# A change to a kernel

A Trainium2 kernel in raw Bass. Each change is traced through the code before it is run; then its result is given, and at the end why.

## The inputs

From the reference program:

~~~python
D_MODEL = 1024
BATCH = 1
SEQ = 1024
DEPTH = 1
CHUNK = 64
HEAD_DIM = 64
HEAD_UNIT = D_MODEL // (4 * HEAD_DIM)
SB_HEADS = HEAD_UNIT
DIFF_HEADS = HEAD_UNIT
CA_HEADS = HEAD_UNIT
SB_WIDTH = SB_HEADS * HEAD_DIM
DIFF_WIDTH = DIFF_HEADS * 2 * HEAD_DIM
CA_WIDTH = CA_HEADS * HEAD_DIM
MIX_WIDTH = SB_WIDTH + DIFF_WIDTH + CA_WIDTH
QKV_WIDTH = 3 * MIX_WIDTH
Q_BLOCK = 128
CA_LEFT_CHUNKS = 8
CA_BAND = (CA_LEFT_CHUNKS + 1) * CHUNK
CA_REL_CLIP = 128
T5_BUCKETS = 32
T5_MAX_DIST = 256
N_GROUPS = 4
EXPERTS_PER_GROUP = 8
N_EXPERTS = N_GROUPS * EXPERTS_PER_GROUP
TOP_K_INNER = 2
D_EXPERT = 512
MOE_BLOCK = 128
EPS = 1e-6
kernel_name = "hybrid_sb_diff_chunk_hmoe"
_drawn_inputs = setup_inputs
def setup_inputs(seed: int = 0) -> dict:
    key = jax.random.key(seed)
    ks = jax.random.split(key, 20)
    f32 = jnp.float32
    def nrm(k, shape, scale):
        return jax.random.normal(k, shape, f32) * scale
    return {
        'x': nrm(ks[0], (BATCH, SEQ, D_MODEL), 1.0),
        't5_bias': nrm(ks[1], (T5_BUCKETS, DIFF_HEADS), 0.1),
        'attn_norm': 1.0 + nrm(ks[2], (DEPTH, D_MODEL), 0.02),
        'w_in': nrm(ks[3], (DEPTH, D_MODEL, QKV_WIDTH), D_MODEL ** -0.5),
        'diff_qk_norm': 1.0 + nrm(ks[4], (DEPTH, 2, HEAD_DIM), 0.02),
        'diff_lambda': nrm(ks[5], (DEPTH, 4, HEAD_DIM), 0.1),
        'diff_subln': 1.0 + nrm(ks[6], (DEPTH, 2 * HEAD_DIM), 0.02),
        'ca_qk_norm': 1.0 + nrm(ks[7], (DEPTH, 2, HEAD_DIM), 0.02),
        'ca_rel_bias': nrm(ks[8], (DEPTH, 2 * CA_REL_CLIP + 1, CA_HEADS), 0.1),
        'w_out': nrm(ks[9], (DEPTH, MIX_WIDTH, D_MODEL), MIX_WIDTH ** -0.5),
        'ffn_norm': 1.0 + nrm(ks[10], (DEPTH, D_MODEL), 0.02),
        'router_group_w': nrm(ks[11], (DEPTH, D_MODEL, N_GROUPS), D_MODEL ** -0.5),
        'router_group_b': nrm(ks[12], (DEPTH, N_GROUPS), 0.01),
        'router_expert_w': nrm(ks[13], (DEPTH, D_MODEL, N_EXPERTS), D_MODEL ** -0.5),
        'router_expert_b': nrm(ks[14], (DEPTH, N_EXPERTS), 0.01),
        'expert_w_gate': nrm(ks[15], (DEPTH, N_EXPERTS, D_MODEL, D_EXPERT), D_MODEL ** -0.5),
        'expert_w_up': nrm(ks[16], (DEPTH, N_EXPERTS, D_MODEL, D_EXPERT), D_MODEL ** -0.5),
        'expert_w_down': nrm(ks[17], (DEPTH, N_EXPERTS, D_EXPERT, D_MODEL), D_EXPERT ** -0.5),
    }
def setup_inputs(seed=0):
    import zlib
    import numpy as np
    out = dict(_drawn_inputs(seed))
    spreads = {}
    factors = {'ca_qk_norm': 8.0,
     'ca_rel_bias': 20.58,
     'router_group_b': 12.213,
     'router_expert_b': 15.423,
     'diff_subln': 3.133,
     'ffn_norm': 3.533}
    for name, (base, spread) in spreads.items():
        noise = np.random.default_rng([zlib.crc32(name.encode()), seed]).standard_normal(out[name].shape)
        drawn = base * np.exp(spread * noise) if base else spread * noise
        out[name] = __import__('jax').numpy.asarray(drawn.astype(out[name].dtype))
    for name, factor in factors.items():
        out[name] = (out[name] * factor).astype(out[name].dtype)
    return out
~~~

## The kernel

This version passes the check below. Parts that the changes do not touch are left out, as marked.

~~~python
import math
from contextlib import ExitStack
import numpy as np
import concourse.bass as bass
from concourse import mybir
ALU = mybir.AluOpType
ACT = mybir.ActivationFunctionType
AX = mybir.AxisListType
F32 = mybir.dt.float32
BF16 = mybir.dt.bfloat16
I32 = mybir.dt.int32
U32 = mybir.dt.uint32
P = 128
BANK = 512
EPS = 1e-6
# ... lines 16 to 24 left out
def t5_runs(lo, hi):
    half = T5_BUCKETS // 2
    exact = half // 2
    runs = []
    for rel in range(lo, hi):
# ... lines 30 to 32 left out
        else:
            b = exact + int(np.float32(np.log(np.float32(n / exact))) / np.float32(math.log(T5_MAX_DIST / exact))
                            * np.float32(half - exact))
            b = min(b, half - 1)
        b += half if rel > 0 else 0
# ... lines 38 to 42 left out
def hybrid_block(nc, x, t5_bias, attn_norm, w_in, diff_qk_norm, diff_lambda, diff_subln, ca_qk_norm,
                 ca_rel_bias, w_out, ffn_norm, group_w, group_b, expert_w, expert_b, w_gate, w_up, w_down, out):
    _, S, D = x.shape
    QKV = w_in.shape[2]
    NE, _, DE = w_gate.shape[1:]
    NG = group_w.shape[2]
    EG = NE // NG
    T = S // P
    KD = D // P
    KE = DE // P
    CH = QKV // BANK
    NR = NG + NE
    NB = NE + TOP * S // P
    SBW = D // 4
# ... lines 57 to 68 left out
    f_rows = nc.dram_tensor("f_rows", [S, D], F32).ap()
    y_rows = nc.dram_tensor("y_rows", [TOP * S, D], F32).ap()
    with ExitStack() as ctx:
# ... lines 72 to 75 left out
        arena = sb("arena", [P, 49152])
# ... lines 77 to 87 left out
        x_all = part(16384, T, D)
        aT = part(24576, KD, S)
        merged = part(24576, T, D)
        w_in_ring = part(32768, 2, KD, BANK)
        a_buf = part(40960, 2, D)
        norm_junk = part(43008, D)
# ... lines 94 to 101 left out
        pt_sb = part(38912, 2, BANK)
        work = part(40960, 6, S)
        squares = part(47104, 2, T, P)
        w_out_sb = part(0, KD, D)
        h2 = part(32768, T, D)
        m_stage = part(22528, 2, D)
        mT = part(40960, 2, KD, P)
        f_buf = part(43008, 2, D)
        fT = part(45056, KD, P)
        out_junk = part(46080, D)
        gu_ring = part(0, 2, KD, 2 * DE)
        gu_first = part(8192, KD, 2 * DE)
        dn_ring = part(2 * KD * 2 * DE, 3, KE, D)
        xg = part(40960, D)
# ... lines 116 to 119 left out
        y_sb = part(44544, D)
# ... lines 121 to 128 left out
        logits = part(47616, T, NR)
        y_tiles = part(0, T, TOP, D)
        ident = sb("ident", [P, P])
        attn_gain = sb("attn_gain", [P, D])
# ... lines 133 to 138 left out
        mhalf = sb("mhalf", [P, 2 * T * 2])
        ss = sb("ss", [P, T])
        ms = sb("ms", [P, T])
        rstd = sb("rstd", [P, T])
# ... lines 143 to 154 left out
        w_r = sb("w_r", [P, KD, NR])
        b_r = sb("b_r", [P, NR])
# ... lines 157 to 199 left out
        psum = ctx.enter_context(nc.psum_tensor("psum", [P, 8, BANK], F32))
# ... lines 201 to 218 left out
        def attention_sems(kind):
            names = ["squared", "qk_ms_ready", "qk_rstd_ready", "staged", "q_tp", "k_tp", "qT_ready",
# ... lines 221 to 233 left out
        SBS, DFS, CAS = attention_sems("sb"), attention_sems("df"), attention_sems("ca")
        s_wout = sem("s_wout"); s_x_again = sem("s_x_again")
        c_stage = sem("c_stage"); c_tp = sem("c_tp"); c_mT_act = sem("c_mT_act"); c_mT_dve = sem("c_mT_dve")
        c_acc = sem("c_acc"); c_h2 = sem("c_h2"); c_sq = sem("c_sq"); c_ms = sem("c_ms"); c_rstd = sem("c_rstd")
        c_f = sem("c_f"); c_fsaved = sem("c_fsaved"); c_ftp = sem("c_ftp")
        c_fT_act = sem("c_fT_act"); c_fT_dve = sem("c_fT_dve"); c_lg = sem("c_lg"); c_logits = sem("c_logits")
# ... lines 240 to 250 left out
        class Plan:
            def __init__(self, kind, s, q, k, v, o, pairs):
                self.kind, self.s, self.q, self.k, self.v, self.o, self.pairs = kind, s, q, k, v, o, pairs
# ... lines 254 to 268 left out
        CA = Plan("ca", CAS, CA_Q, CA_K, CA_V, CA_O, CA_PAIRS)
        def cols(first, p, width=P, step=P):
            return bass.ds(p * step + first, width)
        def wait_alone(eng, semaphore, value):
            eng.wait_ge(semaphore, value)
            eng.sem_inc(s_waits_met, 1)
# ... lines 275 to 281 left out
        def _(sp):
            for i in range(4):
                sp.dma_start(x_all[:, i, :], x_rows[i * P:(i + 1) * P, :]).then_inc(s_x[i], 16)
            sp.dma_start(attn_gain[:, :], attn_norm.to_broadcast([P, D])).then_inc(s_gain, 16)
# ... lines 286 to 289 left out
            for j in range(2):
                sp.dma_start(w_in_ring[:, j, :, :], w_in_tiles[:, :, j * BANK:(j + 1) * BANK]).then_inc(w_landed[j], 16)
            with sp.Fori(1, CH // 2) as i:
                for j in range(2):
                    sp.wait_ge(acc_ready, i * 2 * T + (j - 1) * T)
                    sp.dma_start(w_in_ring[:, j, :, :], w_in_tiles[:, :, bass.ds(i * 2 * BANK + j * BANK, BANK)]) \
                        .then_inc(w_landed[j], 16)
            def bias_loads(a, line, width, tiles):
                with sp.Fori(0, a.pairs) as p:
                    sp.wait_ge(a.s["z_read"], p * a.units + 2)
                    for m in range(tiles):
                        src = bass.AP(line.tensor, (p * tiles + m) * line.shape[1], [[1, P], [1, width]])
                        sp.dma_start(bias_tiles[:, m, 0:width], src).then_inc(a.s["bias_landed"], 16)
            sp.wait_ge(n_a, T)
            sp.dma_start(attn_gain[:, :], ffn_norm.to_broadcast([P, D])).then_inc(s_gain, 16)
            sp.wait_ge(s_lines_out, 32)
            sp.wait_ge(acc_act, 2 + CH * T // 2)
            sp.wait_ge(acc_dve, 2 + CH * T // 2)
            bias_loads(DF, t5_line, S, 1)
            sp.wait_ge(DFS["merged_ready"], DF_PAIRS * DF.results)
            bias_loads(CA, ca_line, CA_W, 2)
            sp.wait_ge(CAS["o_read"], 2 + CA.pairs * CA.results)
            sp.wait_ge(CAS["staged"], 2 * (CA.pairs + 1))
            sp.dma_start(w_out_sb, w_out[0].rearrange("(k p) n -> p k n", p=P)).then_inc(s_wout, 16)
            for j in range(2):
                half = T // 2 * P
                sp.dma_start(h2[:, j * (T // 2):(j + 1) * (T // 2), :],
                             x_rows[j * half:(j + 1) * half, :].rearrange("(t p) d -> p t d", p=P)).then_inc(s_x_again, 16)
            sp.dma_start(gu_first[:, :, 0:DE], w_gate[0, 0].rearrange("(k p) n -> p k n", p=P)).then_inc(gate_landed, 16)
# ... lines 319 to 325 stand in the diff
                slot = (b + 1) % 2
                sp.wait_ge(xg_landed, b * 16 + 16)
                wait_alone(sp, u_ready, b)
                sp.wait_ge(gate_landed, b * 16)
                sp.dma_start(gu_ring[:, slot, :, 0:DE], w_gate[0, e, :, :].rearrange("(k p) n -> p k n", p=P)) \
                    .then_inc(gate_landed, 16)
                sp.wait_ge(up_landed, b * 16)
                sp.dma_start(gu_ring[:, slot, :, DE:2 * DE], w_up[0, e, :, :].rearrange("(k p) n -> p k n", p=P)) \
                    .then_inc(up_landed, 16)
                sp.wait_ge(y_ready, b * 2)
                sp.wait_ge(down_landed, b * 16)
                sp.dma_start(dn_ring[:, b % 3, :, :], w_down[0, e, :, :].rearrange("(k p) n -> p k n", p=P)) \
                    .then_inc(down_landed, 16)
            sp.wait_ge(y_stored, last_b * 16 + 16)
            sp.wait_ge(y_ready, last_b * 2 + 6)
            y_t = y_rows.rearrange("(t c p) d -> p t c d", p=P, c=TOP)
            for i in range(4):
                sp.dma_start(y_tiles[:, i, :, :], y_t[:, i, :, :]).then_inc(s_y[i], 16)
            for i in range(4):
                sp.wait_ge(s_y[i], 48)
                sp.dma_start(y_tiles[:, 4 + i, :, :], y_t[:, 4 + i, :, :]).then_inc(s_y[i], 16)
            out_t = out[0].rearrange("(t p) d -> t p d", p=P)
            for t in range(T):
                sp.wait_ge(f_out, t + 1)
                sp.dma_start(out_t[t], h2[:, t, :]).then_inc(out_stored, 16)
            sp.wait_ge(out_stored, 16 * T)
        @block.tensor
        def _(pe):
# ... lines 354 to 359 stand in the diff
            def transpose_tile(src, first_bank):
                for k in range(KD):
                    last = pe.transpose(psum[:, first_bank + k // 4, (k % 4) * P:(k % 4 + 1) * P],
                                        src[:, k * P:(k + 1) * P], ident[:, :])
                return last
            with pe.Fori(0, T // 2) as i:
                for j in range(2):
                    pe.wait_ge(n_a, i * 2 + (j + 1))
                    pe.wait_ge(n_aT_act, i * 2 + (j + 1))
                    pe.wait_ge(n_aT_dve, i * 2 + (j + 1))
                    transpose_tile(a_buf[:, j, :], 2 * j).then_inc(n_tp, 1)
            with pe.Fori(0, CH // 2) as i:
                for j in range(2):
                    pe.wait_ge(w_landed[j], i * 16 + 16)
                    for t in range(T):
                        pe.wait_ge(n_aT_act, 2 + t + 1)
# ... lines 376 to 381 left out
            def transpose_qk(a, p):
                pe.wait_ge(a.s["staged"], p * 2 + 2)
# ... lines 384 to 391 left out
            def logits_of(a, p, u):
# ... lines 393 to 396 left out
                for c in range(0, n * P, BANK):
                    w = min(BANK, n * P - c)
                    last = pe.matmul(psum[:, 2 * m + c // BANK, 0:w], qT[rows, t * P:(t + 1) * P],
# ... lines 400 to 426 left out
            with pe.Fori(0, SB.pairs) as p:
# ... lines 428 to 434 left out
            pe.wait_ge(SBS["o_read"], 2 + SB.pairs * SB.results)
            with pe.Fori(0, DF.pairs) as p:
# ... lines 437 to 442 left out
                        logits_of(DF, p, 2 * s + 1)
                    if s >= 2:
                        result_of(DF, p, s - 2)
            pe.wait_ge(DFS["merged_ready"], DF.pairs * DF.results)
            with pe.Fori(0, CA.pairs) as p:
                transpose_qk(CA, p)
                for s in range(CA.units + 2):
                    if s >= 2:
                        transpose_weights(CA, p, s - 2, work[:, (s - 2) % 4, :])
                    if s < CA.units:
                        logits_of(CA, p, s)
                    if s >= 2:
                        result_of(CA, p, s - 2)
            pe.wait_ge(CAS["o_read"], 2 + CA.pairs * CA.results)
            def merged_tile(i, j):
# ... lines 458 to 477 stand in the diff
                for k in range(KD):
# ... lines 479 to 490 stand in the diff
            for t in range(T - 1):
                later = T - 1 - t
                rhs = bass.AP(hot_sum[:, t, :].tensor, t * NE, [[T * NE, P], [0, later], [1, NE]])
                pe.matmul(ranks[:, t + 1:T, :], ones_b[:, :], rhs, start=(t == 0), stop=False, skip_group_check=True)
            pe.matmul(ranks, tri[:, :], hot_sum[:, :, :], start=False, stop=True, skip_group_check=True)
            for t in range(T):
                last = pe.matmul(psum[:, 1, 0:NE], ones_b[:, :], hot_sum[:, t, :], start=(t == 0), stop=(t == T - 1))
            last.then_inc(r_counted, 1)
            pe.wait_ge(r_vals, 1)
            n = 0
            for t in range(T):
                for c in range(TOP):
                    last = pe.matmul(psum[:, 2, 0:3 * NB], pos_hot[:, c, t, :],
                                     blk_vals[:, c, t, :, :].rearrange("p a b -> p (a b)"),
                                     start=(n == 0), stop=(n == TOP * T - 1))
# ... lines 506 to 528 left out
            def down(b, slot):
# ... lines 530 to 533 left out
                for n in range(2):
                    for k in range(KE):
                        last = pe.matmul(psum[:, 2 + n, :], hT[:, k, :], dn_ring[:, slot, k, n * BANK:(n + 1) * BANK],
# ... lines 537 to 543 left out
            with pe.Fori(1, last_b + 1) as b:
# ... lines 545 to 551 left out
        def _(act):
            act.sem_inc(n_aT_act, 2)
            act.sem_inc(n_sq, 1)
            act.sem_inc(c_sq, 1)
            act.sem_inc(acc_act, 2)
            for a in (SB, DF, CA):
                act.sem_inc(a.s["pt_sb0"], 1)
            act.sem_inc(SBS["o_read"], 2)
            act.sem_inc(c_mT_act, 1)
            act.sem_inc(y_act, 1)
# ... lines 562 to 568 left out
            for half in range(2):
                for n, gain in enumerate((diff_qk_norm, ca_qk_norm)):
                    act.dma_start(qk_gain[HEAD * half:HEAD * (half + 1), 2 * n:2 * n + 2],
# ... lines 572 to 574 left out
            act.dma_start(w_r[:, :, NG:NR], expert_w[0].rearrange("(k p) n -> p k n", p=P)).then_inc(s_const, 16)
            act.dma_start(b_r[:, 0:NG], group_b.to_broadcast([P, NG])).then_inc(s_const, 16)
            act.dma_start(b_r[:, NG:NR], expert_b.to_broadcast([P, NE])).then_inc(s_const, 16)
            def copy_half(dst, src, done):
                act.copy(dst, src).then_inc(done, 1)
            with act.Fori(0, T // 4) as i:
                for j in range(4):
                    act.wait_ge(s_x[j], i * 16 + 16)
                    act.wait_ge(n_sq, i * 4 + (j + 1))
                    act.activation(norm_junk, x_all[:, bass.ds(i * 4 + j, 1), :].rearrange("p a b -> p (a b)"), ACT.Square,
                                   accum_out=ss[:, bass.ds(i * 4 + j, 1)]).then_inc(n_sq, 1)
            with act.Fori(0, T // 2) as i:
                for j in range(2):
                    act.wait_ge(n_tp, i * 2 + (j + 1))
                    act.copy(aT[:, 0:4, bass.ds(i * 2 * P + j * P, P)],
# ... lines 590 to 595 left out
            with act.Fori(0, CH) as i:
                for t in range(0, T, 2):
                    act.wait_ge(acc_ready, i * T + (t + 1))
                    act.copy(proj[:, t, bass.ds(i * BANK, BANK)], psum[:, 4 + t % 4, :]).then_inc(acc_act, 1)
            def copy_kT(a, p, gain):
                act.wait_ge(a.s["k_tp"], p + 1)
                for c in range(2):
                    act.activation(kT[:, c * BANK:(c + 1) * BANK], psum[:, 2 + c, :], ACT.Copy, scale=gain) \
                        .then_inc(a.s["kT_ready"], 1)
            def copy_pt0(a, p, r):
# ... lines 606 to 608 left out
                act.copy(pt_sb[:, 0, 0:w], psum[:, 4, 0:w]).then_inc(a.s["pt_sb0"], 1)
            def squares_of(a, p):
                for n, first in enumerate((a.q, a.k)):
                    act.wait_ge(a.s["qk_ms_ready"], p * 2 + 1)
                    act.activation(squares[:, n, :, :], proj[:, :, cols(first, p)], ACT.Square) \
                        .then_inc(a.s["squared"], 1)
            def exp_rows(a, p, u, slot, stat, m):
# ... lines 616 to 618 left out
                act.activation(work[:, slot, 0:w], work[:, slot, 0:w], ACT.Exp, bias=low[:, stat, m:m + 1], scale=-1.0,
                               accum_out=total[:, stat, m:m + 1]).then_inc(a.s["summed" if a.kind == "df" else "p_ready"], 1)
# ... lines 621 to 634 left out
            def sb_merge(p, r):
                act.wait_ge(SBS["o_ready"], p * SB.results + (r + 1))
                act.copy(merged[:, r // 2, cols(SB_O + HEAD * (r % 2), p, HEAD)], psum[:, 6 + r % 2, 0:HEAD]) \
# ... lines 638 to 640 left out
            with act.Fori(0, SB.pairs) as p:
# ... lines 642 to 651 left out
            act.wait_ge(SBS["o_read"], 2 + SB.pairs * SB.results)
            act.preload_act_table_set("exp_and_others")
            squares_of(DF, 0)
            with act.Fori(0, DF.pairs) as p:
# ... lines 656 to 658 left out
                        copy_pt0(DF, p, s - 2)
                    if s < T:
                        for m in range(2):
                            exp_rows(DF, p, 2 * s + m, 2 * (s % 3) + m, s % 4, m)
                    if s == 2:
                        squares_of(DF, p + 1)
            act.wait_ge(DFS["merged_ready"], DF.pairs * DF.results)
            squares_of(CA, 0)
            with act.Fori(0, CA.pairs) as p:
                copy_kT(CA, p, qk_gain[:, 3:4])
                for s in range(CA.units + 2):
                    if s >= 2:
                        copy_pt0(CA, p, s - 2)
                    if s < CA.units:
                        exp_rows(CA, p, s, s % 4, s % 4, 0)
# ... lines 674 to 692 stand in the diff
            act.activation(e_sec[:, :], e_gap[:, :], ACT.Exp).then_inc(r_esec, 1)
            def copy_xT(b):
                act.wait_ge(x_tp, b + 1)
                act.copy(xT[:, 0:4, :], psum[:, 4, :].rearrange("p (a b) -> p a b", a=4)).then_inc(xT_act, 1)
            def silu_of(b):
                act.wait_ge(g_ready, b + 1)
                act.activation(silu, psum[:, 0, :], ACT.Silu).then_inc(silu_ready, 1)
            def copy_hT(b):
                act.wait_ge(h_tp, b + 1)
                act.copy(hT, psum[:, 6, :].rearrange("p (a b) -> p a b", a=KE)).then_inc(hT_ready, 1)
            def copy_y(b, first=False):
                act.wait_ge(y_ready, b * 2 + 5)
                if not first:
                    act.wait_ge(y_stored, b * 16)
                act.copy(y_sb[:, 0:BANK], psum[:, 2, :]).then_inc(y_act, 1)
# ... lines 708 to 718 left out
            with act.Fori(1, last_b) as b:
# ... lines 720 to 723 left out
        def _(dve):
            dve.sem_inc(n_aT_dve, 2)
            dve.sem_inc(acc_dve, 2)
            for a in (SB, DF, CA):
                dve.sem_inc(a.s["pt_sb1"], 1)
                dve.sem_inc(a.s["z_read"], 2)
            for a in (DF, CA):
                dve.sem_inc(a.s["o_read"], 2)
                dve.sem_inc(a.s["qk_ms_ready"], 2)
            dve.sem_inc(c_mT_dve, 1)
            dve.sem_inc(c_h2, 2)
            dve.sem_inc(c_logits, 1)
            dve.sem_inc(y_dve, 1)
            dve.memset(ones[:, :], 1.0)
            dve.memset(mhalf[:, :], -0.5).then_inc(s_dve_const, 1)
            dve.wait_ge(s_gain, 16)
            for t in range(T):
                dve.wait_ge(n_sq, t + 2)
                dve.tensor_scalar(ms[:, t:t + 1], ss[:, t:t + 1], 1.0 / D, EPS, ALU.mult, ALU.add).then_inc(n_ms, 1)
# ... lines 743 to 745 left out
                dve.scalar_tensor_tensor(a_buf[:, t % 2, :], x_all[:, t, :], rstd[:, t:t + 1], attn_gain[:, :],
                                         ALU.mult, ALU.mult).then_inc(n_a, 1)
# ... lines 748 to 756 left out
            for n in range(2):
                if n:
                    dve.wait_ge(s_lam_sum, n)
                dve.tensor_tensor_reduce(out=lam_junk[:, :], in0=lam_in[:, 2 * n * HEAD:(2 * n + 1) * HEAD],
                                         in1=lam_in[:, (2 * n + 1) * HEAD:(2 * n + 2) * HEAD], scale=1.0, scalar=0.0,
                                         op0=ALU.mult, op1=ALU.add, accum_out=lam_sum[:, n:n + 1]).then_inc(s_lam_sum, 1)
# ... lines 763 to 766 left out
            for c in (0, 2):
                dve.tensor_scalar(qk_gain[:, c:c + 1], qk_gain[:, c:c + 1], SCALE, None, ALU.mult).then_inc(s_lam, 1)
            dve.tensor_scalar(subln[:, :], subln[:, :], 1.0 - LAM_INIT, None, ALU.mult).then_inc(s_lam, 1)
            with dve.Fori(0, CH) as i:
                for t in range(1, T, 2):
                    dve.wait_ge(acc_ready, i * T + (t + 1))
                    dve.tensor_copy(proj[:, t, bass.ds(i * BANK, BANK)], psum[:, 4 + t % 4, :]).then_inc(acc_dve, 1)
            dve.wait_ge(s_lam, 5)
            def copy_qT(a, p, gain):
                dve.wait_ge(a.s["q_tp"], p + 1)
                for c in range(2):
                    dve.tensor_scalar(qT[:, c * BANK:(c + 1) * BANK], psum[:, c, :], gain, None, ALU.mult) \
# ... lines 779 to 786 left out
            def mean_squares(a, p):
                dve.wait_ge(a.s["squared"], p * 2 + 2)
                dve.tensor_reduce(qk_ss[:, :, :].rearrange("p n g -> p (n g)"),
                                  squares.rearrange("p n t (h d) -> p (n t h) d", h=2), AX.X, ALU.add) \
                    .then_inc(a.s["qk_ms_ready"], 1)
                dve.wait_ge(a.s["qk_ms_ready"], p * 2 + 3)
                dve.tensor_scalar(qk_ms[:, :, :], qk_ss[:, :, :], 1.0 / HEAD, EPS, ALU.mult, ALU.add) \
                    .then_inc(a.s["qk_ms_ready"], 1)
            def biased(a, p, u, slot, stat, m, tile):
# ... lines 796 to 799 left out
                dve.tensor_tensor_reduce(out=work[:, slot, 0:w], in0=banks(2 * (u % 2), 2)[:, 0:w],
                                         in1=bias_tiles[:, tile, 0:w][:, ::-1], scale=-1.0, scalar=-LOWEST,
                                         op0=ALU.add, op1=ALU.min, accum_out=low[:, stat, m:m + 1]) \
# ... lines 803 to 810 left out
            def sb_softplus(p, u):
                w, buf = SB.keys(u // 2)[1] * P, u % 2
                dve.wait_ge(SBS["lp_ready"], p * SB.units + (u + 1))
                dve.scalar_tensor_tensor(work[:, 2 + buf, 0:w], banks(2 * buf, 2)[:, 0:w], 0.0, work[:, 2 + buf, 0:w],
                                         ALU.max, ALU.add).then_inc(SBS["sp_ready"], 1)
            def sb_exponent(p, u):
                w, buf = SB.keys(u // 2)[1] * P, u % 2
                dve.wait_ge(SBS["sp_masked"], p * SB.units + (u + 1))
                dve.tensor_tensor_scan(work[:, 4 + buf, 0:w][:, ::-1], ones[:, 0:1].to_broadcast([P, w]),
                                       work[:, 2 + buf, 0:w][:, ::-1], 0.0, ALU.mult, ALU.add).then_inc(SBS["scanned"], 1)
# ... lines 821 to 823 left out
            with dve.Fori(0, SB.pairs) as p:
# ... lines 825 to 832 left out
            def df_mix(p, t):
# ... lines 834 to 837 left out
                dve.tensor_scalar(mix[:, st:st + 1], inv[:, st, 1:2], total[:, st, 0:1], neg_lam[:, :], ALU.mult,
                                  ALU.mult).then_inc(DFS["inverse"], 1)
                w, buf = (t + 1) * P, 2 * (t % 3)
                dve.wait_ge(DFS["inverse"], p * 2 * T + (2 * t + 2))
                dve.scalar_tensor_tensor(work[:, buf, 0:w], work[:, buf + 1, 0:w], mix[:, st:st + 1], work[:, buf, 0:w],
                                         ALU.mult, ALU.add).then_inc(DFS["p_ready"], 1)
            def df_result(p, t):
                dve.wait_ge(DFS["o_ready"], p * T + (t + 1))
                dve.tensor_scalar(yd[:, t % 2, :], psum[:, 6 + t % 2, 0:P], inv[:, t % 4, 0:1], None, ALU.mult) \
                    .then_inc(DFS["o_read"], 1)
                dve.wait_ge(DFS["o_read"], p * T + (t + 3))
                dve.tensor_tensor_reduce(out=yd_junk[:, :], in0=yd[:, t % 2, :], in1=yd[:, t % 2, :], scale=1.0,
                                         scalar=0.0, op0=ALU.mult, op1=ALU.add,
                                         accum_out=yd_ss[:, t % 2:t % 2 + 1]).then_inc(DFS["yd_ss_ready"], 1)
                dve.wait_ge(DFS["yd_ss_ready"], p * T + (t + 1))
                dve.tensor_scalar(yd_ms[:, t % 2:t % 2 + 1], yd_ss[:, t % 2:t % 2 + 1], 1.0 / P, EPS, ALU.mult,
                                  ALU.add).then_inc(DFS["yd_ms_ready"], 1)
            def df_merge(p, t):
                dve.wait_ge(DFS["yd_rstd_ready"], p * T + (t + 1))
                dve.scalar_tensor_tensor(merged[:, t, cols(DF_O, p)], yd[:, t % 2, :], yd_rstd[:, t % 2:t % 2 + 1],
                                         subln[:, :], ALU.mult, ALU.mult).then_inc(DFS["merged_ready"], 1)
            dve.wait_ge(SBS["o_read"], 2 + SB.pairs * SB.results)
            mean_squares(DF, 0)
            with dve.Fori(0, DF.pairs) as p:
# ... lines 862 to 879 left out
            dve.wait_ge(DFS["merged_ready"], DF.pairs * DF.results)
            mean_squares(CA, 0)
            with dve.Fori(0, CA.pairs) as p:
                copy_qT(CA, p, qk_gain[:, 2:3])
                mask_bias(CA, p, 2)
                dve.wait_ge(CAS["bias_ready"], p + 1)
                for s in range(CA.units + 3):
# ... lines 887 to 891 left out
                    if 1 <= s <= CA.units:
                        dve.wait_ge(CAS["p_ready"], p * CA.units + s)
                        dve.reciprocal(inv[:, (s - 1) % 4, 0:1], total[:, (s - 1) % 4, 0:1]).then_inc(CAS["inverse"], 1)
                    if s == 5:
                        mean_squares(CA, p + 1)
                    if s >= 3:
                        r = s - 3
                        dve.wait_ge(CAS["o_ready"], p * CA.results + (r + 1))
                        dve.wait_ge(CAS["inverse"], p * CA.results + (r + 1))
                        dve.tensor_scalar(merged[:, r // 2, cols(CA_O + HEAD * (r % 2), p, HEAD)],
                                          psum[:, 6 + r % 2, 0:HEAD], inv[:, r % 4, 0:1], None, ALU.mult) \
                            .then_inc(CAS["o_read"], 1)
            def row(tensor, i, j):
                return tensor[:, bass.ds(i * 2 + j, 1), :].rearrange("p a b -> p (a b)")
            dve.wait_ge(CAS["o_read"], 2 + CA.pairs * CA.results)
# ... lines 907 to 933 stand in the diff
                    ins.then_inc(told, 1)
                    dve.wait_ge(told, 1)
                else:
                    steps[0] += 1
                    ins.then_inc(r_dve, 1)
                    dve.wait_ge(r_dve, steps[0])
            def over(ap, axis, n):
                dims = [list(d) for d in ap.ap]
                return bass.AP(ap.tensor, ap.offset, dims[:1 + axis] + [[0, n]] + dims[1 + axis:])
            dve.wait_ge(c_logits, T + 1)
            step(dve.memset(g8[:, :, :], LOWEST))
            step(dve.tensor_copy(g8[:, :, 0:NG], logits[:, :, 0:NG]))
            for t in range(T):
                last = dve.max(g_top[:, t, :], g8[:, t, :])
            step(last)
            for t in range(T):
                last = dve.max_index(g_idx[:, t, :], g_top[:, t, :], g8[:, t, :])
            step(last)
            step(dve.tensor_tensor(g_exp[:, :, :], logits[:, :, 0:NG], over(g_top[:, :, 0], 1, NG), ALU.subtract), r_gexp_in)
            step(dve.tensor_copy(g_sel[:, :], g_idx[:, :, 0]))
            step(dve.tensor_tensor(g_hot[:, :, :], over(iota_f[:, 0:NG], 0, T), over(g_sel[:, :], 1, NG), ALU.is_equal))
            step(dve.tensor_tensor(e_all[:, :, :, :], logits[:, :, NG:NR].rearrange("p t (g e) -> p t g e", g=NG),
                                   over(g_hot[:, :, :], 2, EG), ALU.mult))
            step(dve.tensor_reduce(e8[:, :, :], e_all[:, :, :, :].rearrange("p t g e -> p t e g"), AX.X, ALU.add))
# ... lines 958 to 965 left out
            step(dve.scalar_tensor_tensor(eid[:, :, :], over(g_sel[:, :], 1, TOP), float(EG), e_idf[:, :, :], ALU.mult,
                                          ALU.add))
# ... lines 968 to 970 left out
            step(dve.tensor_tensor(hot_sum[:, :, :], hot[:, 0, :, :], hot[:, 1, :, :], ALU.add), r_hot)
            dve.wait_ge(r_gexp, 1)
            step(dve.tensor_reduce(g_sum[:, :], g_exp[:, :, :], AX.X, ALU.add))
            step(dve.reciprocal(g_w[:, :], g_sum[:, :]))
            dve.wait_ge(r_esec, 1)
            step(dve.tensor_scalar(e_den[:, :], e_sec[:, :], 1.0, None, ALU.add))
            step(dve.reciprocal(e_inv[:, :], e_den[:, :]))
            step(dve.tensor_tensor(gates[:, :, 0], g_w[:, :], e_inv[:, :], ALU.mult))
            step(dve.tensor_tensor(gates[:, :, 1], gates[:, :, 0], e_sec[:, :], ALU.mult))
            dve.wait_ge(r_counted, 1)
            step(dve.tensor_scalar(cnt_i[:, :], psum[:, 1, 0:NE], float(P - 1), None, ALU.add))
            step(dve.tensor_scalar(cnt_i[:, :], cnt_i[:, :], 7, None, ALU.arith_shift_right))
            step(dve.tensor_scalar(nblk[:, :], cnt_i[:, :], 1.0, None, ALU.max))
            step(dve.tensor_tensor_scan(blk_end[:, :], ones[:, 0:1].to_broadcast([P, NE]), nblk[:, :], 0.0, ALU.mult,
                                        ALU.add))
            step(dve.tensor_tensor(blk_start[:, :], blk_end[:, :], nblk[:, :], ALU.subtract))
            ranks = psum[:, 0, 0:T * NE].rearrange("p (t e) -> p t e", t=T)
            for c in range(TOP):
                step(dve.tensor_tensor(picked[:, c, :, :], ranks, hot[:, c, :, :], ALU.mult))
            step(dve.tensor_reduce(rank[:, :, :], picked[:, :, :, :], AX.X, ALU.add))
            for c in range(TOP):
                step(dve.tensor_tensor(picked[:, c, :, :], over(blk_start[:, :], 0, T), hot[:, c, :, :], ALU.mult))
            step(dve.tensor_reduce(first_blk[:, :, :], picked[:, :, :, :], AX.X, ALU.add))
# ... lines 994 to 998 left out
            step(dve.tensor_tensor(blk[:, :, :], first_blk[:, :, :], hi_f[:, :, :], ALU.add))
            for c in range(TOP):
# ... lines 1001 to 1004 left out
                step(dve.tensor_scalar(blk_vals[:, c, :, 0, :], blk_hot[:, c, :, :], part_id[:, 0:1], None, ALU.mult))
                step(dve.tensor_tensor(blk_vals[:, c, :, 1, :], blk_hot[:, c, :, :], over(tile_id[:, :], 1, NB), ALU.mult))
                step(dve.tensor_scalar(blk_vals[:, c, :, 2, :], blk_hot[:, c, :, :], float(c), None, ALU.mult))
            step(dve.tensor_scalar(last_i[0:1, 0:1], blk_end[0:1, NE - 1:NE], 1.0, None, ALU.subtract), r_vals)
            step(dve.tensor_tensor(be_cmp[:, :, :], over(blk_end[0:1, :], 0, NB), over(iota_f[0:1, 0:NB], 1, NE), ALU.is_le))
            step(dve.tensor_reduce(be_f[:, :], be_cmp[:, :, :], AX.X, ALU.add))
# ... lines 1011 to 1013 left out
            step(dve.tensor_scalar(empty[:, :], told[:, 0, :], 0.0, 65536.0, ALU.is_equal, ALU.mult))
            step(dve.scalar_tensor_tensor(empty[:, :], told[:, 0, :], 1.0, empty[:, :], ALU.subtract, ALU.add))
            step(dve.scalar_tensor_tensor(row_f[:, 0, :], told[:, 1, :], float(P), empty[:, :], ALU.mult, ALU.add))
            step(dve.scalar_tensor_tensor(row_f[:, 1, :], told[:, 1, :], float(P), row_f[:, 0, :], ALU.mult, ALU.add))
            step(dve.scalar_tensor_tensor(row_f[:, 1, :], told[:, 2, :], float(P), row_f[:, 1, :], ALU.mult, ALU.add))
# ... lines 1019 to 1022 left out
            def hidden(b):
                dve.wait_ge(u_ready, b + 2)
                dve.wait_ge(silu_ready, b + 1)
                dve.tensor_tensor(hid, silu, psum[:, 1, :], ALU.mult).then_inc(h_ready, 1)
            def copy_y(b, first=False):
# ... lines 1028 to 1030 left out
                dve.tensor_copy(y_sb[:, BANK:2 * BANK], psum[:, 3, :]).then_inc(y_dve, 1)
# ... lines 1032 to 1041 left out
            with dve.Fori(1, last_b) as b:
                block_of(b)
            copy_y(last_b)
            for t in range(T):
                dve.wait_ge(s_y[t % 4], 16 * (t // 4 + 3))
                dve.scalar_tensor_tensor(h2[:, t, :], y_tiles[:, t, 0, :], gates[:, t, 0:1], h2[:, t, :], ALU.mult,
                                         ALU.add).then_inc(f_part, 1)
                dve.wait_ge(f_part, t + 1)
                dve.scalar_tensor_tensor(h2[:, t, :], y_tiles[:, t, 1, :], gates[:, t, 1:2], h2[:, t, :], ALU.mult,
                                         ALU.add).then_inc(f_out, 1)
        @block.gpsimd
        def _(pool):
            pool.sem_inc(c_fsaved, 32)
# ... lines 1055 to 1059 left out
            for t in range(T):
                pool.wait_ge(n_ms, t + 1)
                pool.tensor_tensor(rstd[:, t:t + 1], ms[:, t:t + 1], mhalf[:, 0:1], ALU.pow).then_inc(n_rstd, 1)
# ... lines 1063 to 1066 left out
            for lo, hi, bucket in t5_runs(-(S - 1), P):
                run = t5_sb[:, P - hi:P - lo]
                last = pool.tensor_scalar(run, run, lines_in[:, bucket:bucket + 1], None, ALU.add)
            last.then_inc(s_lines, 1)
            near = P + CLIP
            pool.tensor_scalar(ca_sb[:, near:CA_LINE], ca_sb[:, near:CA_LINE], lines_in[:, T5_BUCKETS:T5_BUCKETS + 1],
                               None, ALU.add)
# ... lines 1074 to 1082 left out
            def stage_plain(a, p):
                for first, stage in ((a.q, q_stage), (a.k, k_stage)):
                    pool.tensor_copy(stage, proj[:, :, cols(first, p)]).then_inc(a.s["staged"], 1)
            def root_mean_squares(a, p):
                pool.wait_ge(a.s["qk_ms_ready"], p * 2 + 4)
                pool.tensor_tensor(qk_rstd[:, :, :], qk_ms[:, :, :], mhalf[:, :].rearrange("p (a b) -> p a b", a=2),
                                   ALU.pow).then_inc(a.s["qk_rstd_ready"], 1)
            def stage_normed(a, p, part_no):
# ... lines 1091 to 1095 left out
                last = pool.tensor_tensor(stage[:, :, h * HEAD:(h + 1) * HEAD], proj[:, :, cols(first + h * HEAD, p, HEAD)],
                                          bass.AP(r.tensor, r.offset, [*[list(d) for d in r.ap], [0, HEAD]]), ALU.mult)
                if h == 1:
                    last.then_inc(a.s["staged"], 1)
# ... lines 1100 to 1107 left out
            with pool.Fori(0, SB.pairs) as p:
# ... lines 1109 to 1116 left out
            pool.wait_ge(SBS["o_read"], 2 + SB.pairs * SB.results)
# ... lines 1118 to 1120 left out
            with pool.Fori(0, DF.pairs) as p:
                for s in range(T + 4):
                    if 3 <= s < T + 3:
                        t = s - 3
                        pool.wait_ge(DFS["yd_ms_ready"], p * T + (t + 1))
                        pool.tensor_tensor(yd_rstd[:, t % 2:t % 2 + 1], yd_ms[:, t % 2:t % 2 + 1], mhalf[:, 0:1],
                                           ALU.pow).then_inc(DFS["yd_rstd_ready"], 1)
                    if s == 3:
                        pool.wait_ge(DFS["k_tp"], p + 1)
                        root_mean_squares(DF, p + 1)
                    if 4 <= s < 8:
                        stage_normed(DF, p + 1, s - 4)
            pool.wait_ge(DFS["merged_ready"], DF.pairs * DF.results)
            root_mean_squares(CA, 0)
            for n in range(4):
                stage_normed(CA, 0, n)
            with pool.Fori(0, CA.pairs) as p:
                pool.wait_ge(CAS["k_tp"], p + 1)
                root_mean_squares(CA, p + 1)
# ... lines 1140 to 1153 stand in the diff
            pool.wait_ge(xg_zero, 1)
            pool.wait_ge(c_fsaved, 16 * T + 32)
            def gather(b):
                pool.tensor_copy(tok_col[:, :], row_i[:, 0, bass.ds(b, 1)]).then_inc(tok_ready, 1)
                wait_alone(pool, tok_ready, b + 1)
                pool.indirect_dma_start(out=xg, out_offset=None, in_=f_rows,
                                        in_offset=bass.IndirectOffsetOnAxis(ap=tok_col[:, 0:1], axis=0),
                                        bounds_check=S - 1, oob_is_err=False).then_inc(xg_landed, 16)
            def scatter(b):
                pool.wait_ge(y_act, b + 2)
                pool.wait_ge(y_dve, b + 2)
                pool.tensor_copy(row_col[:, :], row_i[:, 1, bass.ds(b, 1)]).then_inc(row_ready, 1)
                wait_alone(pool, row_ready, b + 1)
                pool.indirect_dma_start(out=y_rows, out_offset=bass.IndirectOffsetOnAxis(ap=row_col[:, 0:1], axis=0),
                                        in_=y_sb, in_offset=None, bounds_check=TOP * S - 1,
# ... lines 1169 to 1173 left out
            with pool.Fori(1, last_b + 1) as b:
# ... lines 1175 to 1200 left out
~~~

## The check

Each version is built for the chip and then run in the instruction-level simulator with its race detector on. The run must end, and the outputs must be finite and agree with the reference within bounds. A version can fail by a data race, a semaphore race, a deadlock, NaN or inf, wrong values, a read of memory that it has not written, or a refusal by the build. The simulator fills memory that was never written with NaN and refuses most reads of bytes that still belong to an earlier tile.

## Change 1, to the kernel above

~~~diff
--- before.py
+++ after.py
@@ -319,7 +319,7 @@
             sp.dma_start(gu_first[:, :, DE:2 * DE], w_up[0, 0].rearrange("(k p) n -> p k n", p=P)).then_inc(up_landed, 16)
             sp.dma_start(dn_ring[:, 0, :, :], w_down[0, 0].rearrange("(k p) n -> p k n", p=P)).then_inc(down_landed, 16)
             sp.wait_ge(r_idx, 1)
-            sp.wait_ge(c_acc, 2 * T)
+            sp.wait_ge(c_acc, 4 + 2 * T)
             last_b = sp.value_load(last_i[0:1, 0:1], min_val=NE - 1, max_val=NB - 2)
             with sp.Fori(1, last_b + 1) as b:
                 e = sp.value_load(be_i[0:1, bass.ds(b, 1)], min_val=0, max_val=NE - 1)
@@ -354,6 +354,7 @@
             for a in (SB, DF, CA):
                 for g in range(2):
                     pe.sem_inc(a.s[f"pt{g}"], a.group_no(g, 0)[1])
+            pe.sem_inc(c_acc, 4)
             pe.sem_inc(u_ready, 1)
             pe.sem_inc(y_ready, 4)
             pe.wait_ge(s_ident, 2)
@@ -458,20 +459,20 @@
                 pe.wait_ge(c_stage, i * 2 + (j + 1))
                 pe.wait_ge(c_mT_act, i * 2 + (j + 1))
                 pe.wait_ge(c_mT_dve, i * 2 + (j + 1))
-                transpose_tile(m_stage[:, j, :], 0).then_inc(c_tp, 1)
+                transpose_tile(m_stage[:, j % 2, :], 0).then_inc(c_tp, 1)
             def out_tile(i, j):
                 pe.wait_ge(c_mT_act, i * 2 + (j + 2))
                 pe.wait_ge(c_mT_dve, i * 2 + (j + 2))
                 for n in range(2):
                     pe.wait_ge(c_h2, i * 4 + (2 * j + n + 1))
                     for k in range(KD):
-                        last = pe.matmul(psum[:, 2 + n, :], mT[:, j, k, :], w_out_sb[:, k, n * BANK:(n + 1) * BANK],
+                        last = pe.matmul(psum[:, 2 + n, :], mT[:, j % 2, k, :], w_out_sb[:, k, n * BANK:(n + 1) * BANK],
                                          start=(k == 0), stop=(k == KD - 1))
                     last.then_inc(c_acc, 1)
             def f_tile(i, j):
                 pe.wait_ge(c_f, i * 2 + (j + 1))
                 pe.wait_ge(c_logits, i * 2 + (j + 1))
-                transpose_tile(f_buf[:, j, :], 4).then_inc(c_ftp, 1)
+                transpose_tile(f_buf[:, j % 2, :], 4).then_inc(c_ftp, 1)
             def router_tile(i, j):
                 pe.wait_ge(c_fT_act, i * 2 + (j + 1))
                 pe.wait_ge(c_fT_dve, i * 2 + (j + 1))
@@ -479,12 +480,19 @@
                     last = pe.matmul(psum[:, 6, 0:NR], fT[:, k, :], w_r[:, k, :], start=(k == 0), stop=(k == KD - 1))
                 last.then_inc(c_lg, 1)
             pe.wait_ge(s_wout, 16)
-            with pe.Fori(0, T // 2) as i:
-                for j in range(2):
-                    merged_tile(i, j)
+            merged_tile(0, 0)
+            merged_tile(0, 1)
+            out_tile(0, 0)
+            with pe.Fori(0, T // 2 - 1) as i:
+                for j in (1, 2):
+                    merged_tile(i, j + 1)
                     out_tile(i, j)
-                    f_tile(i, j)
-                    router_tile(i, j)
+                    f_tile(i, j - 1)
+                    router_tile(i, j - 1)
+            out_tile(T // 2 - 1, 1)
+            for j in range(2):
+                f_tile(T // 2 - 1, j)
+                router_tile(T // 2 - 1, j)
             pe.wait_ge(r_hot, 1)
             pe.wait_ge(s_pool_const, 1)
             ranks = psum[:, 0, 0:T * NE].rearrange("p (t e) -> p t e", t=T)
@@ -674,19 +682,36 @@
                     if s == 4:
                         squares_of(CA, p + 1)
             act.wait_ge(CAS["o_read"], 2 + CA.pairs * CA.results)
-            with act.Fori(0, T // 2) as i:
-                for j in range(2):
-                    act.wait_ge(c_tp, i * 2 + (j + 1))
-                    act.copy(mT[:, j, 0:4, :], psum[:, 0, :].rearrange("p (a b) -> p a b", a=4)).then_inc(c_mT_act, 1)
-                    act.wait_ge(c_h2, i * 4 + (2 * j + 4))
-                    act.wait_ge(c_sq, i * 2 + (j + 1))
-                    act.activation(out_junk, h2[:, bass.ds(i * 2 + j, 1), :].rearrange("p a b -> p (a b)"), ACT.Square,
-                                   accum_out=ss[:, bass.ds(i * 2 + j, 1)]).then_inc(c_sq, 1)
-                    act.wait_ge(c_f, i * 2 + (j + 1))
-                    act.wait_ge(c_fsaved, i * 32 + 16 * (j + 2))
-                    act.dma_start(f_rows[bass.ds(i * 2 * P + j * P, P), :], f_buf[:, j, :]).then_inc(c_fsaved, 16)
-                    act.wait_ge(c_ftp, i * 2 + (j + 1))
-                    act.copy(fT[:, 0:4, :], psum[:, 4, :].rearrange("p (a b) -> p a b", a=4)).then_inc(c_fT_act, 1)
+            def copy_mT(i, j):
+                act.wait_ge(c_tp, i * 2 + (j + 1))
+                act.wait_ge(c_acc, i * 4 + (2 * j + 2))
+                act.copy(mT[:, j % 2, 0:4, :], psum[:, 0, :].rearrange("p (a b) -> p a b", a=4)).then_inc(c_mT_act, 1)
+            def square_sum(i, j):
+                act.wait_ge(c_h2, i * 4 + (2 * j + 4))
+                act.wait_ge(c_sq, i * 2 + (j + 1))
+                act.activation(out_junk, h2[:, bass.ds(i * 2 + j, 1), :].rearrange("p a b -> p (a b)"), ACT.Square,
+                               accum_out=ss[:, bass.ds(i * 2 + j, 1)]).then_inc(c_sq, 1)
+            def store_f(i, j):
+                act.wait_ge(c_f, i * 2 + (j + 1))
+                act.wait_ge(c_fsaved, i * 32 + 16 * (j + 2))
+                act.dma_start(f_rows[bass.ds(i * 2 * P + j * P, P), :], f_buf[:, j % 2, :]).then_inc(c_fsaved, 16)
+            def copy_fT(i, j):
+                act.wait_ge(c_ftp, i * 2 + (j + 1))
+                act.copy(fT[:, 0:4, :], psum[:, 4, :].rearrange("p (a b) -> p a b", a=4)).then_inc(c_fT_act, 1)
+            copy_mT(0, 0)
+            copy_mT(0, 1)
+            square_sum(0, 0)
+            store_f(0, 0)
+            with act.Fori(0, T // 2 - 1) as i:
+                for j in (1, 2):
+                    copy_mT(i, j + 1)
+                    square_sum(i, j)
+                    copy_fT(i, j - 1)
+                    store_f(i, j)
+            square_sum(T // 2 - 1, 1)
+            copy_fT(T // 2 - 1, 0)
+            store_f(T // 2 - 1, 1)
+            copy_fT(T // 2 - 1, 1)
             act.wait_ge(r_gexp_in, 1)
             act.activation(g_exp[:, :, :], g_exp[:, :, :], ACT.Exp).then_inc(r_gexp, 1)
             act.wait_ge(r_esec_in, 1)
@@ -907,27 +932,47 @@
             dve.wait_ge(s_pool_const, 1)
             dve.wait_ge(s_gain, 32)
             dve.wait_ge(s_x_again, 32)
-            with dve.Fori(0, T // 2) as i:
-                for j in range(2):
-                    dve.wait_ge(c_tp, i * 2 + (j + 1))
-                    dve.tensor_copy(mT[:, j, 4:8, :], psum[:, 1, :].rearrange("p (a b) -> p a b", a=4)) \
-                        .then_inc(c_mT_dve, 1)
-                    for n in range(2):
-                        half = h2[:, bass.ds(i * 2 + j, 1), n * BANK:(n + 1) * BANK].rearrange("p a b -> p (a b)")
-                        dve.wait_ge(c_acc, i * 4 + (2 * j + n + 1))
-                        dve.tensor_tensor(half, psum[:, 2 + n, :], half, ALU.add).then_inc(c_h2, 1)
-                    dve.wait_ge(c_sq, i * 2 + (j + 2))
-                    dve.tensor_scalar(ms[:, bass.ds(i * 2 + j, 1)], ss[:, bass.ds(i * 2 + j, 1)], 1.0 / D, EPS, ALU.mult,
-                                      ALU.add).then_inc(c_ms, 1)
-                    dve.wait_ge(c_rstd, i * 2 + (j + 1))
-                    dve.wait_ge(c_fsaved, i * 32 + 16 * (j + 1))
-                    dve.scalar_tensor_tensor(f_buf[:, j, :], row(h2, i, j), rstd[:, bass.ds(i * 2 + j, 1)],
-                                             attn_gain[:, :], ALU.mult, ALU.mult).then_inc(c_f, 1)
-                    dve.wait_ge(c_ftp, i * 2 + (j + 1))
-                    dve.tensor_copy(fT[:, 4:8, :], psum[:, 5, :].rearrange("p (a b) -> p a b", a=4)) \
-                        .then_inc(c_fT_dve, 1)
-                    dve.wait_ge(c_lg, i * 2 + (j + 1))
-                    dve.tensor_tensor(row(logits, i, j), psum[:, 6, 0:NR], b_r[:, :], ALU.add).then_inc(c_logits, 1)
+            def copy_mT(i, j):
+                dve.wait_ge(c_tp, i * 2 + (j + 1))
+                dve.wait_ge(c_acc, i * 4 + (2 * j + 2))
+                dve.tensor_copy(mT[:, j % 2, 4:8, :], psum[:, 1, :].rearrange("p (a b) -> p a b", a=4)) \
+                    .then_inc(c_mT_dve, 1)
+            def residual(i, j):
+                for n in range(2):
+                    half = h2[:, bass.ds(i * 2 + j, 1), n * BANK:(n + 1) * BANK].rearrange("p a b -> p (a b)")
+                    dve.wait_ge(c_acc, i * 4 + (2 * j + n + 5))
+                    dve.tensor_tensor(half, psum[:, 2 + n, :], half, ALU.add).then_inc(c_h2, 1)
+            def copy_fT(i, j):
+                dve.wait_ge(c_ftp, i * 2 + (j + 1))
+                dve.tensor_copy(fT[:, 4:8, :], psum[:, 5, :].rearrange("p (a b) -> p a b", a=4)).then_inc(c_fT_dve, 1)
+            def second_norm(i, j):
+                dve.wait_ge(c_sq, i * 2 + (j + 2))
+                dve.tensor_scalar(ms[:, bass.ds(i * 2 + j, 1)], ss[:, bass.ds(i * 2 + j, 1)], 1.0 / D, EPS, ALU.mult,
+                                  ALU.add).then_inc(c_ms, 1)
+                dve.wait_ge(c_rstd, i * 2 + (j + 1))
+                dve.wait_ge(c_fsaved, i * 32 + 16 * (j + 1))
+                dve.scalar_tensor_tensor(f_buf[:, j % 2, :], row(h2, i, j), rstd[:, bass.ds(i * 2 + j, 1)],
+                                         attn_gain[:, :], ALU.mult, ALU.mult).then_inc(c_f, 1)
+            def router_logits(i, j):
+                dve.wait_ge(c_lg, i * 2 + (j + 1))
+                dve.tensor_tensor(row(logits, i, j), psum[:, 6, 0:NR], b_r[:, :], ALU.add).then_inc(c_logits, 1)
+            copy_mT(0, 0)
+            copy_mT(0, 1)
+            residual(0, 0)
+            second_norm(0, 0)
+            with dve.Fori(0, T // 2 - 1) as i:
+                for j in (1, 2):
+                    copy_mT(i, j + 1)
+                    residual(i, j)
+                    copy_fT(i, j - 1)
+                    second_norm(i, j)
+                    router_logits(i, j - 1)
+            residual(T // 2 - 1, 1)
+            copy_fT(T // 2 - 1, 0)
+            second_norm(T // 2 - 1, 1)
+            router_logits(T // 2 - 1, 0)
+            copy_fT(T // 2 - 1, 1)
+            router_logits(T // 2 - 1, 1)
             steps = [0]
             def step(ins, told=None):
                 if told is not None:
@@ -1140,14 +1185,23 @@
                 for n in range(4):
                     stage_normed(CA, p + 1, n)
             pool.wait_ge(CAS["o_read"], 2 + CA.pairs * CA.results)
-            with pool.Fori(0, T // 2) as i:
+            def stage_merged(i, j):
+                pool.wait_ge(c_tp, i * 2 + (j - 1))
+                pool.tensor_copy(m_stage[:, j % 2, :], merged[:, bass.ds(i * 2 + j, 1), :].rearrange("p a b -> p (a b)")) \
+                    .then_inc(c_stage, 1)
+            def inverse_root(i, j):
+                pool.wait_ge(c_ms, i * 2 + (j + 1))
+                pool.tensor_tensor(rstd[:, bass.ds(i * 2 + j, 1)], ms[:, bass.ds(i * 2 + j, 1)], mhalf[:, 0:1],
+                                   ALU.pow).then_inc(c_rstd, 1)
+            pool.wait_ge(CAS["staged"], 2 * (CA.pairs + 1))
+            for j in range(2):
+                pool.tensor_copy(m_stage[:, j, :], merged[:, j, :]).then_inc(c_stage, 1)
+            with pool.Fori(0, T // 2 - 1) as i:
                 for j in range(2):
-                    pool.wait_ge(c_mT_act, i * 2 + (j + 1))
-                    pool.tensor_copy(m_stage[:, j, :], merged[:, bass.ds(i * 2 + j, 1), :].rearrange("p a b -> p (a b)")) \
-                        .then_inc(c_stage, 1)
-                    pool.wait_ge(c_ms, i * 2 + (j + 1))
-                    pool.tensor_tensor(rstd[:, bass.ds(i * 2 + j, 1)], ms[:, bass.ds(i * 2 + j, 1)], mhalf[:, 0:1],
-                                       ALU.pow).then_inc(c_rstd, 1)
+                    stage_merged(i, j + 2)
+                    inverse_root(i, j)
+            for j in range(2):
+                inverse_root(T // 2 - 1, j)
             pool.wait_ge(c_h2, 2 * T + 2)
             pool.memset(xg, 0.0).then_inc(xg_zero, 1)
             pool.wait_ge(r_table, 1)
~~~

### Trace

**1. The diff in order.**
- SP: the tail wait on `c_acc` becomes `4 + 2 * T`.
- PE start: adds `sem_inc(c_acc, 4)`.
- PE body: slots of `m_stage`, `mT` and `f_buf` become `j % 2`. The loop is skewed, so merged runs one tile ahead of out, and out one ahead of f and router. Banks 0-1, 2-3, 4-5 and 6.
- ACT: four helpers, a prologue, a three-trip loop and a tail. The mT copy gains a `c_acc` wait.
- DVE: the same shape, with residual waits at `+5`.
- Pool: staging runs two tiles ahead, gated by `c_tp`. It gains a wait on `CAS["staged"]` and drops the one on `c_mT_act`.

Below, g = 2i + j is the tile number and T = 8.

**2. `c_acc` totals.** PE adds 4, then two per `out_tile`, so the final value is 4 + 16 = 20. SP waits for 20, which means all eight tiles. Residual (g, n) waits for `i*4 + (2*j + n + 5)` = 2g+n+5, which is 4 plus the 2g+n+1 completed groups. g=0: 5 and 6. g=3: 11 and 12. g=7: 19 and 20. The printed readers of `c_acc` (SP, residual, mT copies) all include the offset. Only PE increments it, and matmuls complete in program order, so a later increment cannot satisfy an earlier wait.

**3. Tile coverage.** PE runs merged 0, merged 1, out 0. Trips i=0..2 with j=1,2 give merged 2..7, out 1..6, f and router 0..5. The tail gives out 7, then f and router 6 and 7. ACT has mT copies 0,1 then 2..7; squares 0, 1..6, 7; stores the same; fT 0..5, 6, 7. DVE matches, with logits 0..5, 6, 7. Pool stages 0, 1, then `stage_merged(i, j + 2)` gives 2..7, and its roots are 0..5, 6, 7. The largest loop index is 2*2+3 = 7, in bounds. Because 2i is even, `j % 2` equals g % 2 even for j = 2 or 3.

**4. Can `m_stage` be overwritten before PE reads it?** Staging g waits for `c_tp >= i*2 + (j - 1)` = g-1, so transposes 0..g-2 are done. g=2 waits for 1, g=7 waits for 6. The last user of the slot is g-2, so it is free. PE needs `c_stage >= g+1` before it reads.

**5. Does the early staging hit live arena bytes?** `m_stage` covers columns 22528 to 24576. The definition of `proj` is left out; with T=8 rows of 3072 it may reach these columns. Pool's last reads of `proj` are the `stage_normed` calls for pair CA.pairs. The new `wait_ge(CAS["staged"], 2 * (CA.pairs + 1))` needs both stages of all pairs+1 rounds to finish. ACT's last square reads precede them through `squared`, `qk_ms_ready` and `root_mean_squares`. `merged` at 24576 is disjoint, and its CA columns are complete by `o_read`; its DF and SB columns were waited on earlier. This place holds up.

**6. mT slots.** ACT and DVE copy g wait for `c_acc >= i*4 + (2*j + 2)` = 2g+2, which is 2g-2 completed groups, or out tiles 0..g-2. g=0 and g=1 ask for 2 and 4, and the seed 4 meets both. g=2 asks for 6, after out 0. g=7 asks for 16, after out 5. Out g-2 is exactly the last reader. Out g waits for both `c_mT` counts at g+2, and with seeds of 1 this means copy g has finished.

**7. Banks 0 to 3.** Merged g waits for both copy counts at g+1, so copies 0..g-1 have released banks 0 and 1. Out (g, n) waits for `c_h2 >= 2g+n+1`. The seed is 2, so 2g+n-1 adds are done, and add (g-1, n) is the last of those. ACT reads bank 0 and DVE reads bank 1, so they do not collide. The Trainium skill's PSUM page makes even disjoint columns in one bank and quadrant a collision between engines, so this gating by bank is what matters.

**8. f path: is `fT` overwritten under router g-1?** f_tile g waits for `c_logits >= g+1`. With seed 1 this means logits 0..g-1 are done, hence router g-1 is finished and bank 6 has been read. Both copies of fT g-1 preceded that router through `c_fT_act` and `c_fT_dve`, so banks 4 and 5 are free. Copies of fT g wait for `c_ftp >= g+1`, after all of this. ACT never waits for `c_lg`, but this chain orders it.

**9. `f_buf`.** DVE norm g rewrites slot g % 2. It waits for `c_fsaved >= 16g + 16`; with seed 32 this is g-1 stores, 0..g-2. g=2 waits for 48, store 0. Does the PE read of g-2 have an end? DVE's preceding `copy_fT(i, j - 1)` waits for `c_ftp >= g`, so transposes up to g-1 are finished. Each store waits for 16g+32, so only one DMA is in flight on the semaphore and partial counts cannot mix.

**10. Same-engine reads on DVE.** Norm g reads h2 written by residual g. Between them stands `c_sq >= g+2`, which ACT gives after `c_h2 >= 2g+4`. `ms` goes through Pool's `c_ms` and returns as `c_rstd >= g+1`. `out_junk` is guarded by `c_sq >= g+1`. Operands keep their old shapes and memories; Pool touches only SBUF.

**11. Is there a cycle at the start?** Pool stages 0 and 1. PE merges 0, copies 0 run, merge 1, copies 1, out 0. DVE adds 0, ACT squares 0. Pool stages 2 (`c_tp` is 1 or more) and roots 0; f 0 is written. PE g=1: merged 2, out 1 (`c_h2 >= 3, 4` from residual 0), f_tile 0, router 0. Router 0 needs fT 0. ACT reaches it after mT 2 and square 1, DVE after mT 2 and residual 1; those need only merged 2 and out 1, issued earlier on PE. Norm 1 needs root 1, which Pool reaches after stage 3 (`c_tp >= 2`). Then logits 0 lets f_tile 1 go.

**12. Middle and end.** g=4: PE merged 5 needs stage 5, behind root 2, and norm 2 feeds root 2 before f_tile 2. Copy mT 5 asks for 12, out 3 done. Tail: out 7 uses mT 7 from g=6. Residual 7, square 7, fT 6 and router 6 follow. DVE does norm 7 (root 7) before logits 6, and f_tile 7 waits for `c_logits >= 8`, logits 6. No engine waits on something placed behind its own wait elsewhere.

**13. After the phase.** `c_logits` ends at 9, `T + 1`. Pool's xg memset over mT waits for `c_h2 >= 18`, which follows every out matmul. `dn_ring` slot 1 (20480 to 24576) overlaps `m_stage`; SP's 20 on `c_acc` and `r_idx` precede it. The ranks reuse bank 0 after the tile 7 copies. Scratch placements in the left-out lines cannot be checked.

**14. Weighing.** No fault is found. The riskiest new access is the ungated first staging into `m_stage`, closed by `pool.wait_ge(CAS["staged"], 2 * (CA.pairs + 1))`. Next is the early mT copy, closed by the new `c_acc` wait. The forecast is that the version passes.

Verdict before the run: it passes the check (chance of passing: 91 in 100).

### Result

The version passed the check.

## Why change 1 passed

A near version failed with a data race:

~~~text
RaceCondition: Single-core race (core 0)
WRITE(arena) without proper synchronization with prior op READ(arena) which is Pool instruction #193, but this WRITE is only synchronized with Pool instructions through #192.
Prior Instruction I-5212 :  PL TensorTensor out=[dt.float32@arena_set+32768:[[49152, 128], [128, 8], [1, 64]]] in=[dt.float32@arena_set:R[Pool_tmp_5219][[49152, 128], [3072, 8], [1, 64]], dt.float32@qk_rstd_set:[[32, 128], [2, 8], [0, 64]]] op=AluOpType.mult 
Current Instruction I-5246 :  PL TensorCopy out=[dt.float32@arena_set+23552:[[49152, 128], [1, 1024]]] in=[dt.float32@arena_set+25600:[[49152, 128], [1, 1024]]]  update:S[c_stage]++1
~~~

From that version to this one:

~~~diff
--- before.py
+++ after.py
@@ -685,5 +685,5 @@
             def copy_mT(i, j):
                 act.wait_ge(c_tp, i * 2 + (j + 1))
-                act.wait_ge(c_acc, i * 4 + 2 * j)
+                act.wait_ge(c_acc, i * 4 + (2 * j + 2))
                 act.copy(mT[:, j % 2, 0:4, :], psum[:, 0, :].rearrange("p (a b) -> p a b", a=4)).then_inc(c_mT_act, 1)
             def square_sum(i, j):
@@ -935,5 +935,5 @@
             def copy_mT(i, j):
                 dve.wait_ge(c_tp, i * 2 + (j + 1))
-                dve.wait_ge(c_acc, i * 4 + 2 * j)
+                dve.wait_ge(c_acc, i * 4 + (2 * j + 2))
                 dve.tensor_copy(mT[:, j % 2, 4:8, :], psum[:, 1, :].rearrange("p (a b) -> p a b", a=4)) \
                     .then_inc(c_mT_dve, 1)
@@ -1194,4 +1194,5 @@
                 pool.tensor_tensor(rstd[:, bass.ds(i * 2 + j, 1)], ms[:, bass.ds(i * 2 + j, 1)], mhalf[:, 0:1],
                                    ALU.pow).then_inc(c_rstd, 1)
+            pool.wait_ge(CAS["staged"], 2 * (CA.pairs + 1))
             for j in range(2):
                 pool.tensor_copy(m_stage[:, j, :], merged[:, j, :]).then_inc(c_stage, 1)
~~~

The two first stagings are the weak place. Pool writes `m_stage[:, j, :]` as soon as CA ends, with no `c_tp` wait. The message prints the `proj` read as 8 rows of stride 3072 inside the arena. Started at 0, row 7 spans columns 21504 to 24576, which contain the write at 23552, the slot for j = 1.

`stage_normed(CA, p + 1, n)` runs one round beyond the last pair. PE's `transpose_qk` waits only for `p * 2 + 2`, so `CAS["o_read"]` never covers that extra round. In the near version TensorCopy I-5246 was therefore unordered with TensorTensor I-5212, Pool instruction #193. `pool.wait_ge(CAS["staged"], 2 * (CA.pairs + 1))` supplies the completion wait; the rule that Pool's issue order is not enough comes from the message.

The old loop held slot 1 back indirectly: `pool.wait_ge(c_mT_act, i * 2 + (j + 1))` needed ACT's first copy, hence PE past `s_wout`, whose load SP issues after the same `staged` count. On a chip harm is unlikely (not run): both instructions cover the same 128 partitions, the GPSIMD page has each core finish its share before the next instruction, and no printed transpose uses the extra round.

The trace in hindsight. The forecast was right. Step 5 decided it: it asked whether early staging hits `proj`, noted that `o_read` speaks for `merged`, and closed the overlap with the `staged` wait. Step 5 rested on a left-out definition, "it may reach these columns"; the message settles that the row does. The recount agrees elsewhere: `c_acc` ends at 4 + 16 = 20, mT copy 7 waits for 16, which is outs 0 to 5, and `c_h2` ends at 18. The pass also settles, for the simulator, the scratch placements that step 13 left open.

To carry over. When a skewed loop lets the first writes into reused memory run without the old handshake, find the last reader, read-ahead rounds with no consumer included, and check that a completion wait covers it, on Pool itself as well.
